# A change to a kernel

A Trainium2 kernel in raw Bass. Each change is traced through the code before it is run; then its result is given, and at the end why.

## The inputs

From the reference program:

~~~python
D_MODEL = 1024
BATCH = 1
SEQ = 1024
DEPTH = 2
GRID_W = 64
CTX_LEN = 256
HEAD_DIM = 64
ROPE_THETA = 10000.0
Q_BLOCK = 128
RMS_EPS = 1e-6
SUBLN_EPS = 1e-5
A_HEADS = D_MODEL // (2 * HEAD_DIM)
A_KV_HEADS = A_HEADS // 4
A_WIDTH = A_HEADS * HEAD_DIM
A_KV_WIDTH = A_KV_HEADS * HEAD_DIM
A_COLS = A_WIDTH + 2 * A_KV_WIDTH
B_HEADS = D_MODEL // (2 * HEAD_DIM)
B_WIDTH = B_HEADS * HEAD_DIM
RWKV_W_LORA = 64
RWKV_A_LORA = 64
RWKV_V_LORA = 32
RWKV_G_LORA = 128
RWKV_GN_EPS = 64e-5
DECAY_SCALE = math.exp(-0.5)
B_SPLITS = (B_WIDTH, 2 * B_WIDTH, 3 * B_WIDTH, 3 * B_WIDTH + RWKV_W_LORA,
            3 * B_WIDTH + RWKV_W_LORA + RWKV_A_LORA)
B_COLS = 3 * B_WIDTH + RWKV_W_LORA + RWKV_A_LORA + RWKV_G_LORA
EVEN_COLS = A_COLS + B_COLS
C_HEADS = D_MODEL // (2 * HEAD_DIM)
C_QK = C_HEADS * 2 * HEAD_DIM
ODD_COLS = 2 * C_QK + C_HEADS * 2 * HEAD_DIM
N_GROUPS = 4
EXPERTS_PER_GROUP = 8
N_EXPERTS = N_GROUPS * EXPERTS_PER_GROUP
TOP_K = 2
EXPERT_BLOCK = 128
~~~

The reference program's inputs, by name, type and shape:

~~~text
x: float32 [1, 1024, 1024]
c: float32 [1, 1024]
ctx: float32 [1, 256, 1024]
c_ctx: float32 [1024]
mod_w: float32 [2, 1024, 6144]
mod_b: float32 [2, 6144]
ev_w_in: float32 [1, 1024, 2560]
ev_w_out: float32 [1, 1024, 1024]
ev_q_gain: float32 [1, 64]
ev_k_gain: float32 [1, 64]
ev_mu_prev: float32 [1, 1792]
ev_mu_next: float32 [1, 1792]
ev_w0: float32 [1, 2, 512]
ev_w2: float32 [1, 2, 64, 512]
ev_a0: float32 [1, 2, 512]
ev_a2: float32 [1, 2, 64, 512]
ev_g2: float32 [1, 128, 512]
ev_k_k: float32 [1, 512]
ev_k_a: float32 [1, 512]
ev_r_k: float32 [1, 8, 64]
ev_gn_w: float32 [1, 512]
ev_gn_b: float32 [1, 512]
ev_v0: float32 [0, 512]
ev_v1: float32 [0, 512, 32]
ev_v2: float32 [0, 32, 512]
od_w_in: float32 [1, 1024, 3072]
od_w_out: float32 [1, 1024, 1024]
od_lq1: float32 [1, 64]
od_lk1: float32 [1, 64]
od_lq2: float32 [1, 64]
od_lk2: float32 [1, 64]
od_subln: float32 [1, 128]
moe_w_grp: float32 [2, 1024, 4]
moe_b_grp: float32 [2, 4]
moe_w_rt: float32 [2, 1024, 32]
moe_b_rt: float32 [2, 32]
moe_w_gate: float32 [2, 32, 1024, 512]
moe_w_up: float32 [2, 32, 1024, 512]
moe_w_down: float32 [2, 32, 512, 1024]
final_gain: float32 [1024]
~~~

## The kernel

This version passes the check below. Parts that the changes do not touch are left out, as marked.

~~~python
import math
from contextlib import ExitStack
import numpy as np
import concourse.bass as bass
from concourse import mybir
F32 = mybir.dt.float32
F32R = mybir.dt.float32r
U32 = mybir.dt.uint32
I32 = mybir.dt.int32
ALU = mybir.AluOpType
ACT = mybir.ActivationFunctionType
AX = mybir.AxisListType
ds = bass.ds
P = 128
D = 1024
KT = D // P
SEQ, CTX = 1024, 256
TOK = SEQ + CTX
NT = TOK // P
# ... lines 20 to 32 left out
NG, EPG, NE = 4, 8, 32
EH = D // 2
MODS = 6 * D
XG, XC = 4, D // 4
SHIFT1, SCALE1, GATE1, SHIFT2, SCALE2, GATE2 = range(6)
class Scope:
# ... lines 39 to 41 left out
    def sb(self, name, shape, dt=F32):
        return self.ctx.enter_context(self.nc.sbuf_tensor(f"{self.tag}_{name}", shape, dt))
    def ps(self, name, shape=(P, 512), dt=F32):
        return self.ctx.enter_context(self.nc.psum_tensor(f"{self.tag}_{name}", list(shape), dt))
    def sem(self, name):
        self.mine.append(self.nc.alloc_semaphore(f"{self.tag}_{name}"))
        return self.mine[-1]
# ... lines 49 to 52 left out
    def __init__(self, sem, base=0):
        self.sem, self.base, self.n = sem, base, 0
    def did(self, ins, by=1):
        ins.then_inc(self.sem, by)
        self.n += by
        return self.base + self.n
# ... lines 59 to 123 left out
def norm_phase(nc, sems, tag, d, layer, which, src, hT, ident_dram, rows_out=None, first=0):
    tiles = NT - first
    with ExitStack() as ctx:
        s = Scope(nc, ctx, sems, tag)
        ident = s.sb("ident", [P, P])
# ... lines 129 to 139 left out
        x_in = [s.sem(f"x_in{u}") for u in range(4)]
# ... lines 141 to 342 left out
def qk_phase(nc, sems, tag, d, projT, tiles, vrows, V, gains=None):
    with ExitStack() as ctx:
        s = Scope(nc, ctx, sems, tag)
        cos, sin = s.sb("cos", [P, SEQ]), s.sb("sin", [P, SEQ])
        ident, ones = s.sb("ident", [P, P]), s.sb("ones", [P, P])
# ... lines 348 to 359 left out
        x_in = [s.sem(f"x_in{u}") for u in range(2)]
# ... lines 361 to 366 left out
        NB = (NT + 3) // 4
# ... lines 368 to 381 left out
        with nc.Block() as block:
# ... lines 383 to 405 left out
            def x_seen(g_index, n):
                before = sum(npairs[:g_index])
                return 16 * (sum(a * b for a, b in zip(nsrc[:g_index], npairs[:g_index])) + (n - before + 1) * nsrc[g_index])
            @block.scalar
            def _(act):
# ... lines 411 to 422 left out
                def store(n, u, src, dst, g):
                    act.wait_ge(o_done, 2 + 2 * n + u + 1)
                    act.dma_start(dst, xn[:, u, :]).then_inc(o_out[u], 16)
# ... lines 426 to 448 left out
            def _(dve):
# ... lines 450 to 476 left out
                def add(n, u, src, dst, g):
# ... lines 478 to 482 left out
            def _(pool):
                pool.wait_ge(const_in, 16 * (8 if gains is not None else 4))
# ... lines 485 to 496 left out
def attn_phase(nc, sems, tag, d, qT, kT, k_tiles, kmap, V, out, units, pairs, q_from, diff):
# ... lines 498 to 519 left out
    with ExitStack() as ctx:
        s = Scope(nc, ctx, sems, tag)
        ident = s.sb("ident", [P, P])
# ... lines 523 to 541 left out
        with nc.Block() as block:
            @block.sync
            def _(sp):
                sp.dma_start(ident[:, :], d["ident"]).then_inc(const_in, 16)
                for i in range(pairs):
                    if i < k_tiles:
                        sp.dma_start(K[:, i, :], kT[i * P:(i + 1) * P, :]).then_inc(k_in[i], 16)
                    sp.dma_start(q[:, i, :], qT[i * P:(i + 1) * P, q_from:TOK]).then_inc(q_in[i], 16)
# ... lines 550 to 615 left out
            def _(dve):
                if diff:
# ... lines 618 to 623 left out
                    dve.sem_inc(lam_done, 1)
                    dve.wait_ge(lam_exp, 1)
                    dve.wait_ge(lam_step, st.did(nc.vector.tensor_tensor(lam[:, 5:6], lam[:, 3:4], lam[:, 2:3], ALU.subtract)))
                    dve.wait_ge(lam_step, st.did(nc.vector.tensor_scalar(lam[:, 6:7], lam[:, 5:6], LAMBDA_INIT, None, ALU.subtract)))
# ... lines 628 to 639 left out
                def combine(n):
# ... lines 641 to 648 left out
                    nc.vector.scalar_tensor_tensor(out=p[:, u, 0, 0:W], in0=p[:, u, 1, 0:W], scalar=mix[:, u:u + 1], in1=p[:, u, 0, 0:W],
                                                   op0=ALU.mult, op1=ALU.add).then_inc(mixed, 1)
# ... lines 651 to 710 left out
GAP = TOK + 1
# ... lines 712 to 717 left out
        self.sem, self.names, self.n = sem, names, 0
    def did(self, name, ins):
        assert self.names[self.n] == name, (self.names[self.n], name)
        self.n += 1
        ins.then_inc(self.sem, 1)
# ... lines 723 to 733 left out
    plan.did(tag, nc.vector.scalar_tensor_tensor(out=o, in0=x[:, 2:2 + GAP], scalar=mu[:, 1:2], in1=o, op0=ALU.mult, op1=ALU.add))
SHIFT_STEPS = ("0", "1", "2", "3", "")
def load_padded(sp, x, rows, sem):
    sp.dma_start(x[:, 1:1 + CTX], rows[:, 0:CTX]).then_inc(sem, 16)
    sp.dma_start(x[:, CTX + 2:GAP + 1], rows[:, CTX:TOK]).then_inc(sem, 16)
def one_column(ap):
    return ap.rearrange("(p o) -> p o", o=1)
def rwkv_shared_phase(nc, sems, d, projT, lora, gate):
    with ExitStack() as ctx:
# ... lines 743 to 746 left out
        zeroed, x_in, mu_in, out_done = (s.sem(n) for n in ("zeroed", "x_in", "mu_in", "out_done"))
        dv = Plan(s.sem("dve"), [f"{t}{i}" for t in ("lora", "gate") for i in SHIFT_STEPS])
        base = 3 * BW
        with nc.Block() as block:
# ... lines 751 to 761 left out
            def _(dve):
                dve.wait_ge(mu_in, 64)
                dve.wait_ge(x_in, 64)
# ... lines 765 to 767 left out
            def _(act):
# ... lines 769 to 771 left out
                dv.wait(act, "gate")
                nc.scalar.activation(gate[:, :], o[:, 1, :], ACT.Sigmoid).then_inc(out_done, 1)
                act.wait_ge(out_done, 3)
def rwkv_prep_phase(nc, sems, j, d, projT, lora, kr, bk, last, vflip, vtok, srk):
    with ExitStack() as ctx:
# ... lines 777 to 781 left out
        col = s.sb("col", [P, 8])
        ones, ident = s.sb("ones", [P, P]), s.sb("ident", [P, P])
# ... lines 784 to 792 left out
        zeroed, x_in, c_in, v_out = (s.sem(n) for n in ("zeroed", "x_in", "c_in", "v_out"))
# ... lines 794 to 800 left out
        with nc.Block() as block:
# ... lines 802 to 815 left out
            def _(sp):
                sp.wait_ge(zeroed, 3)
                for i in (2, 1, 0):
                    c0 = i * BW + j * P
                    for m, name in enumerate(("ev_mu_prev", "ev_mu_next")):
                        sp.dma_start(mu[:, i, m:m + 1], one_column(d[name][0, c0:c0 + P])).then_inc(x_in, 16)
# ... lines 822 to 825 left out
                for c, src in cols:
                    sp.dma_start(col[:, c:c + 1], one_column(src)).then_inc(c_in, 16)
# ... lines 828 to 832 left out
                sp.dma_start(ident[:, :], d["ident"]).then_inc(c_in, 16)
# ... lines 834 to 900 left out
            def _(dve):
                dve.wait_ge(x_in, 16 * 12)
# ... lines 903 to 945 left out
        self.sem, self.names, self.n = sem, names, 0
    def did(self, name, ins):
        assert self.names[self.n % len(self.names)] == name, (self.names[self.n % len(self.names)], name)
        self.n += 1
        ins.then_inc(self.sem, 1)
# ... lines 951 to 953 left out
def rwkv_scan_phase(nc, sems, j, d, kr, bk, last, vflip, yout):
    ROUNDS = NCK // 2
    CR = CTXCK // 2
    with ExitStack() as ctx:
        s = Scope(nc, ctx, sems, f"rs{j}")
        ident, levels = s.sb("ident", [P, P]), s.sb("levels", [P, 6, P])
# ... lines 960 to 973 left out
        c_in, zeroed, y_sum, y_out = (s.sem(n) for n in ("c_in", "zeroed", "y_sum", "y_out"))
# ... lines 975 to 1003 left out
        with nc.Block() as block:
            @block.sync
            def _(sp):
# ... lines 1007 to 1009 left out
                for h in range(2):
                    sp.dma_start(yout[:, (2 * j + h) * HD:(2 * j + h + 1) * HD].rearrange("(e t) v -> t e v", t=CK), y[h * CK:(h + 1) * CK, 0, :, :]).then_inc(y_out, 16)
                sp.wait_ge(y_out, 32)
# ... lines 1013 to 1054 left out
            def _(pe):
                pe.wait_ge(c_in, 64)
                def body(m, par, inv, seq, ctx_inv, ctx_seq):
# ... lines 1058 to 1089 left out
                    def turn_rows():
                        for g in GS:
                            if not (isinstance(m, int) and m == 0):
                                va.wait(pe, f"X5{g}", m - 1)
                            for dr in DIRS:
                                x = nc.tensor.transpose(bankY[g][:, dr * P:(dr + 1) * P], BK[:, g, dr, :, :].rearrange("p a t -> p (a t)"), ident[:, :])
                            pa.did(f"T{g}", x)
# ... lines 1097 to 1172 left out
            def _(act):
# ... lines 1174 to 1186 left out
                def body(m, par, inv, seq, ctx_inv, ctx_seq):
# ... lines 1188 to 1201 left out
                    def turned():
                        if not (isinstance(m, int) and m < 2):
                            pb.wait(act, "d11", m - 2)
                        for g in GS:
                            pa.wait(act, f"T{g}", m)
                            T = bankY[g][:, 0:256].rearrange("p (d t) -> p d t", d=2)
# ... lines 1208 to 1242 left out
            def _(dve):
# ... lines 1244 to 1308 left out
                nc.vector.tensor_tensor(y[:, 0, :, :], y[:, 0, :, :], y[:, 1, :, :], ALU.add).then_inc(y_sum, 1)
# ... lines 1310 to 1320 left out
def readout_phase(nc, sems, d, y, gate, vtok, srk, out):
    with ExitStack() as ctx:
# ... lines 1323 to 1330 left out
        x_in, o_out = [s.sem(f"x_in{u}") for u in range(2)], [s.sem(f"o_out{u}") for u in range(2)]
        US = range(2)
        dv = Rounds(s.sem("dve"), [f"{n}{u}" for n in ("sum", "mean", "cen", "var", "rs", "nrm", "add", "out") for u in US])
# ... lines 1334 to 1339 left out
        with nc.Block() as block:
            @block.sync
            def _(sp):
# ... lines 1343 to 1345 left out
                for u in US:
                    sp.sem_inc(o_out[u], 16)
                def store(i, m):
                    for u in US:
                        dv.wait(sp, f"out{u}", m)
                        sp.dma_start(out[ds(i * (2 * P) + u * P, P), AW:AW + BW], o[:, u, :]).then_inc(o_out[u], 16)
                def body(i, m, _c):
                    for u in US:
                        if not is0(m):
                            dv.wait(sp, f"cen{u}", m - 1)
                        sp.dma_start(x[:, u, :], y[ds(i * (2 * P) + u * P, P), :]).then_inc(x_in[u], 16)
# ... lines 1357 to 1363 left out
            def _(pool):
                pool.wait_ge(c_in, 48)
                def body(i, m, cond):
# ... lines 1367 to 1371 left out
                    for u in US:
                        if not is0(m):
                            dv.wait(pool, f"add{u}", m - 1)
# ... lines 1375 to 1405 left out
            def _(dve):
                nc.vector.memset(eps[:, :], GN_EPS).then_inc(eps_set, 1)
                def body(i, m, _c):
                    for u in US:
                        dve.wait_ge(x_in[u], 16 * m + 16)
# ... lines 1411 to 1429 left out
                    for u in US:
                        pp.wait(dve, f"g{u}", m)
                        dv.wait(dve, f"add{u}", m)
# ... lines 1433 to 1435 left out
def outproj_phase(nc, sems, tag, d, layer, o_dram, w_dram, src, dst, first=0, subln=None):
    LAMBDA_INIT = 0.8 - 0.6 * math.exp(-0.3)
    US = range(2)
    with ExitStack() as ctx:
        s = Scope(nc, ctx, sems, tag)
        ident = s.sb("ident", [P, P])
        w = s.sb("w", [P, 2, D])
        wh, wl = s.sb("wh", [P, KT, D], F32R), s.sb("wl", [P, KT, D], F32R)
        gate = s.sb("gate", [P, 2, D])
# ... lines 1445 to 1450 left out
        o_in, x_in, x_out = ([s.sem(f"{n}{u}") for u in US] for n in ("o_in", "x_in", "x_out"))
# ... lines 1452 to 1465 left out
        with nc.Block() as block:
            @block.sync
            def _(sp):
                sp.dma_start(ident[:, :], d["ident"]).then_inc(c_in, 16)
                for c in range(2):
                    sp.dma_start(gate[:, c, :], row_of(d["mods"][layer, c, GATE1 * D:(GATE1 + 1) * D])).then_inc(c_in, 16)
                if pre:
                    sp.dma_start(sub[:, :], row_of(subln)).then_inc(c_in, 16)
                def store(i, m):
                    for u in US:
                        dv.wait(sp, f"x1{u}", m)
                        sp.dma_start(dst[ds(i * (2 * P) + u * P, P), :], x[:, u, :]).then_inc(x_out[u], 16)
                def body(i, m, _c):
# ... lines 1479 to 1484 left out
                    for u in US:
                        if not is0(m):
                            sp.wait_ge(x_out[u], 16 * m)
                        sp.dma_start(x[:, u, :], src[ds(i * (2 * P) + u * P, P), :]).then_inc(x_in[u], 16)
# ... lines 1489 to 1572 left out
            def _(dve):
# ... lines 1574 to 1578 left out
                for k in range(KT):
                    dve.wait_ge(w_lead, k + 1)
                    nc.vector.tensor_tensor(wl[:, k, :], w[:, k % 2, :], wh[:, k, :].bitcast(F32), ALU.subtract).then_inc(w_rest, 1)
                def body(i, m, cond):
# ... lines 1583 to 1592 left out
                    for u in US:
                        for b in US:
                            ac.wait(dve, f"T{b}{u}", m)
                            at = (slice(None), u, slice(4 * b, 4 * b + 4), slice(None))
                            dv.did(f"lo{b}{u}", nc.vector.tensor_tensor(ol[at], tr[u][b][:, :].rearrange("p (k t) -> p k t", k=4), oh[at].bitcast(F32), ALU.subtract))
                    for u in US:
                        for b in US:
                            pp.wait(dve, f"o{b}{u}", m)
                            dv.did(f"g{b}{u}", nc.vector.tensor_tensor(t[:, u, b * 512:(b + 1) * 512], acc[u][b][:, :], gate[:, cond, b * 512:(b + 1) * 512], ALU.mult))
                        dve.wait_ge(x_in[u], 16 * m + 16)
                        for b in US:
                            dv.wait(dve, f"g{b}{u}", m)
                            dv.did(f"x{b}{u}", nc.vector.tensor_tensor(x[:, u, b * 512:(b + 1) * 512], t[:, u, b * 512:(b + 1) * 512], x[:, u, b * 512:(b + 1) * 512], ALU.add))
# ... lines 1606 to 1616 stand in the diff
        self.eng, self.sem, self.n = eng, sem, 0
    def did(self, ins):
        ins.then_inc(self.sem, 1)
        self.n += 1
        self.eng.wait_ge(self.sem, self.n)
def route_phase(nc, sems, tag, d, layer, hT, first, slot_dram, slots, gates, tok, table):
    T = NT - first
    TD = NG + NE
    with ExitStack() as ctx:
        s = Scope(nc, ctx, sems, tag)
        wr = s.sb("wr", [P, KT, TD])
        bias = s.sb("bias", [P, TD])
        ident, ones, before, iota = (s.sb(n, [P, P]) for n in ("ident", "ones", "before", "iota"))
        desc = s.sb("desc", [P, EPG])
        tokid = s.sb("tokid", [P, NT])
        zero, steps = s.sb("zero", [P, P]), s.sb("steps", [P, P])
        lgT = s.sb("lgT", [TD, TOK])
# ... lines 1634 to 1641 left out
        OH = s.sb("OH", [P, 2, T, NE])
        A = s.sb("A", [P, T, NE])
        tb = s.sb("tb", [P, T + 1, NE])
        rank = s.sb("rank", [P, T, NE])
        c32 = s.sb("c32", [P, 8, NE])
        cmp = s.sb("cmp", [P, NBT * NE])
        quad = s.sb("quad", [P, 1])
        sf = s.sb("sf", [P, 2, T])
        tf = s.sb("tf", [P, T_COLS])
        bo = s.sb("bo", [P, 2, NBT])
        back = s.sb("back", [NBT, BR])
# ... lines 1653 to 1658 left out
        a_done, rank_done, slots_done, zeroed, filled, scattered, back_in, back_t, chain, zsem = (s.sem(n) for n in (
            "a_done", "rank_done", "slots_done", "zeroed", "filled", "scattered", "back_in", "back_t", "chain", "zsem"))
# ... lines 1661 to 1663 left out
        with nc.Block() as block:
            @block.sync
            def _(sp):
# ... lines 1667 to 1669 left out
                sp.dma_start(ident[:, :], d["ident"]).then_inc(c_in, 16)
                sp.dma_start(ones[:, :], d["ones"]).then_inc(c_in, 16)
                sp.dma_start(before[:, :], d["before"]).then_inc(c_in, 16)
                sp.dma_start(iota[:, :], d["iota"]).then_inc(c_in, 16)
# ... lines 1674 to 1679 left out
                sp.dma_start(slot_dram.rearrange("(n p) o -> n (p o)", p=BR), zero[0:NBT, 0:BR]).then_inc(filled, 16)
                sp.wait_ge(scattered, 16 * 2 * T)
                sp.dma_start(back[:, :], slot_dram.rearrange("(n p) o -> n (p o)", p=BR)).then_inc(back_in, 16)
# ... lines 1683 to 1694 left out
            def _(pe):
# ... lines 1696 to 1705 left out
                pe.wait_ge(a_done, 1)
                rows = A[:, :, :].rearrange("p t e -> p (t e)")
                nc.tensor.matmul(bankR[:, 0:T * NE], before[:, :], rows, start=True, stop=True).then_inc(rank_done, 1)
                nc.tensor.matmul(acc[0][:, 0:T * NE], ones[:, :], rows, start=True, stop=True).then_inc(rank_done, 1)
                pe.wait_ge(spread_done, 1)
                nc.tensor.transpose(bankT[:, 0:NBT], back4[:, :, :].rearrange("n c t -> n (c t)"), ident[0:NBT, 0:NBT]).then_inc(back_t, 1)
# ... lines 1712 to 1721 left out
            def _(dve):
# ... lines 1723 to 1738 left out
                dve.sem_inc(exp_in, 1)
# ... lines 1740 to 1748 left out
                c.did(V.tensor_tensor(e8[:, 1, :, :], w8[:, 0, :, :], along(EM, EPG), ALU.subtract))
                dve.sem_inc(exp_in, 1)
                dve.wait_ge(exp_done, 2)
                for k, m in ((0, M1), (1, M2)):
# ... lines 1753 to 1755 left out
                    if k == 0:
                        c.did(V.scalar_tensor_tensor(out=e8[:, 1, :, :], in0=oh[:, 0, :, :], scalar=-2.0, in1=e8[:, 0, :, :], op0=ALU.mult, op1=ALU.add))
                    c.did(V.tensor_tensor(OH[:, k, :, :].rearrange("p t (g e) -> p t g e", e=EPG), group,
                                          oh[:, k, :, :].rearrange("p t (o e) -> p t o e", o=1).to_broadcast([P, T, NG, EPG]), ALU.mult))
                c.did(V.tensor_tensor(A[:, :, :], OH[:, 0, :, :], OH[:, 1, :, :], ALU.add))
                dve.sem_inc(a_done, 1)
                c.did(V.tensor_tensor(one(SUM), one(M1), one(M2), ALU.add))
# ... lines 1763 to 1768 left out
                for t in range(T):
                    c.did(V.tensor_tensor(tb[:, t + 1, :], tb[:, t, :], acc[0][:, t * NE:(t + 1) * NE], ALU.add))
                c.did(V.tensor_tensor(rank[:, :, :], bankR[:, 0:T * NE].rearrange("p (t e) -> p t e", e=NE), tb[:, 0:T, :], ALU.add))
                count = tb[:, T, :]
                NB, BST, KEY, POS, ORD, BO = range(6)
                col = lambda i: c32[:, i, :]
                def tally(out, left, right, op, a, b, weight=None):
                    m = cmp[:, 0:a * b].rearrange("p (a b) -> p a b", b=b)
                    c.did(V.tensor_tensor(m, left, right, op))
                    if weight is not None:
                        c.did(V.tensor_tensor(m, m, weight, ALU.mult))
                    c.did(V.reduce_sum(out, m, AX.X))
                rows_ = lambda z, a, b: z.rearrange("p (a o) -> p a o", o=1).to_broadcast([P, a, b])
# ... lines 1782 to 1787 stand in the diff
                c.did(V.tensor_scalar(col(ORD), col(POS), -1.0, 2.0 * NE - 1.0, ALU.mult, ALU.add))
                c.did(V.tensor_tensor(col(ORD), col(ORD), col(POS), ALU.min))
                tally(col(BST), cols_(col(ORD), NE, NE), rows_(col(ORD), NE, NE), ALU.is_lt, NE, NE, cols_(col(NB), NE, NE))
                c.did(V.tensor_scalar(col(BST), col(BST), float(BR), None, ALU.mult))
                c.did(V.tensor_tensor(rank[:, :, :], rank[:, :, :], cols_(col(BST), T, NE), ALU.add))
                for k in range(2):
                    m = cmp[:, 0:T * NE].rearrange("p (t e) -> p t e", e=NE)
                    c.did(V.tensor_tensor(m, rank[:, :, :], OH[:, k, :, :], ALU.mult))
                    c.did(V.reduce_sum(sf[:, k, :], m, AX.X))
                c.did(V.tensor_copy(slots[:, :, :], sf[:, :, :]))
                dve.sem_inc(slots_done, 1)
# ... lines 1799 to 1815 stand in the diff
                dve.wait_ge(back_t, 1)
                c.did(V.tensor_scalar(tokf[:, :], bankT[:, 0:NBT], quad[:, 0:1], None, ALU.add))
                c.did(V.tensor_copy(tok[:, :], tokf[:, :]))
def experts_phase(nc, sems, tag, d, layer, rows, yb, tok, table, fill):
# ... lines 1820 to 1826 stand in the diff
        w = s.sb("w", [P, WR * WCOLS])
        idx = s.sb("idx", [P, 2], U32)
        x = s.sb("x", [P, 2, XC])
        xT = s.sb("xT", [P, 2, 2, XG, BR])
        sg, a = s.sb("sg", [P, 2, HC]), s.sb("a", [P, 2, 2, P])
        aT = s.sb("aT", [P, 2, 2, 2, BR])
        y = s.sb("y", [P, 4, XC])
# ... lines 1834 to 1842 stand in the diff
        pieces = rows.rearrange("t (c n) -> (t c) n", c=XG)
        def load(eng, col, most, least=0):
            return eng.value_load(table[0:1, col], min_val=least, max_val=most)
        def quads(eng):
            return load(eng, slice(T_QUAD, T_QUAD + 1), MQ, 1)
        with nc.Block() as block:
            @block.sync
            def _(sp):
                sp.dma_start(ident[:, :], d["ident"]).then_inc(c_in, 16)
                def fetch(u, e, tiles, part):
                    if tiles is not None:
                        sp.wait_ge((h_done, h_done, y_done)[part], tiles)
                    name, at, kk, n = (("moe_w_gate", 0, KT, EH), ("moe_w_up", UP, KT, EH), ("moe_w_down", DOWN, HT, D))[part]
                    to = w[:, u * WCOLS + at:u * WCOLS + at + kk * n]
                    if part < 2:
                        sp.dma_start(to.rearrange("p (o k n) -> p o k n", o=1, n=n),
                                     d[name][layer].rearrange("e (p k) n -> p e k n", k=kk)[:, ds(e, 1), :, :]).then_inc(w_in[part][u], 16)
# ... lines 1860 to 1880 stand in the diff
                    for u in range(WR):
                        step(WR * i + u, u, True, (u - 1, i + 1) if u else (WR - 1, i))
# ... lines 1883 to 1894 stand in the diff
                n = quads(pool) * 2
                def gather(b, p):
                    nc.gpsimd.tensor_copy(idx[:, p:p + 1], tok[:, ds(b, 1)]).then_inc(idx_done, 1)
                    pool.wait_ge(idx_done, b + 1)
                    pool.sem_inc(go, 1)
# ... lines 1900 to 1935 stand in the diff
                        for g in range(4):
# ... lines 1937 to 1995 stand in the diff
                n = quads(dve)
                nc.vector.memset(a[0:2 * BR, :, :, :], 0.0).then_inc(a_blank, 1)
                def rows_turned(b, p):
                    dve.wait_ge(xtr, b + 1)
                    nc.vector.tensor_copy(xT[:, p, :, :, :].rearrange("p e c t -> p (e c t)"), bX[p][:, 0:2 * P]).then_inc(xT_done, 1)
                def product(b, p):
                    dve.wait_ge(sg_done, b + 1)
                    nc.vector.tensor_tensor(a[2 * BR:P, p, :, :], sg[2 * BR:P, p, :].rearrange("p (m h) -> p h m", h=2),
                                            bH[p][2 * BR:P, 0:HC].rearrange("p (m h) -> p h m", h=2), ALU.mult).then_inc(a_done, 1)
                def hidden_turned(b, p):
                    dve.wait_ge(atr, b + 1)
                    nc.vector.tensor_copy(aT[:, p, :, :, :].rearrange("p h g t -> p (h g t)"), bA[p][:, 0:4 * BR]).then_inc(aT_done, 1)
                def result(b, u, i):
                    dve.wait_ge(y_done, b + 1)
                    dve.wait_ge(y_out[u], 16 * i + 16)
# ... lines 2011 to 2027 stand in the diff
    with ExitStack() as ctx:
        s = Scope(nc, ctx, sems, tag)
        gate = s.sb("gate", [P, 2, D])
        fg, eps = s.sb("fg", [P, D]), s.sb("eps", [P, 1])
        idx = s.sb("idx", [P, 2, 2, 1], U32)
        yr = s.sb("yr", [P, 2, 2, D])
        x, t, sq = (s.sb(n, [P, 2, D]) for n in ("x", "t", "sq"))
        ss, sd, rs = (s.sb(n, [P, 2]) for n in ("ss", "sd", "rs"))
        gt = s.sb("gt", [P, 2, 2])
        c_in, eps_set = s.sem("c_in"), s.sem("eps_set")
        y_in, x_in, x_out = ([s.sem(f"{n}{u}") for u in US] for n in ("y_in", "x_in", "x_out"))
        po = Rounds(s.sem("pool"), [f"idx{u}" for u in US])
        dv = Rounds(s.sem("dve"), [f"{n}{u}" for u in US for n in ("g", "a", "b")] + [f"mod{u}" for u in US] + [f"x{u}" for u in US] + ([f"{n}{u}" for n in ("rs", "out") for u in US] if fin else []))
# ... lines 2041 to 2044 left out
        with nc.Block() as block:
            @block.sync
            def _(sp):
                for c in range(2):
                    sp.dma_start(gate[:, c, :], row_of(d["mods"][layer, c, GATE2 * D:(GATE2 + 1) * D])).then_inc(c_in, 16)
                if fin:
                    sp.dma_start(fg[:, :], row_of(final_gain)).then_inc(c_in, 16)
                def body(i, m, _c):
                    for u in US:
                        if not is0(m):
                            sp.wait_ge(x_out[u], 16 * m)
                        sp.dma_start(x[:, u, :], src[ds(i * (2 * P) + u * P, P), :]).then_inc(x_in[u], 16)
                pair_loop(sp, first, body)
            @block.gpsimd
            def _(pool):
                pool.wait_ge(c_in, 16 * (3 if fin else 2))
                def body(i, m, cond):
# ... lines 2062 to 2065 left out
                    for u in US:
# ... lines 2067 to 2069 left out
                        pool.sem_inc(go, 1)
                        for k in range(2):
                            nc.gpsimd.indirect_dma_start(yr[:, u, k, :], None, yb[:, :], bass.IndirectOffsetOnAxis(idx[:, u, k, :], 0)).then_inc(y_in[u], 16)
                pair_loop(pool, first, body)
            @block.vector
            def _(dve):
                nc.vector.memset(eps[:, :], RMS_EPS).then_inc(eps_set, 1)
                dve.wait_ge(c_in, 16 * (3 if fin else 2))
                def body(i, m, cond):
# ... lines 2079 to 2090 left out
                    for u in US:
                        dv.wait(dve, f"mod{u}", m)
                        dve.wait_ge(x_in[u], 16 * m + 16)
# ... lines 2094 to 2122 left out
def build(nc, d, out):
# ... lines 2124 to 2129 left out
    slot_dram, yb = dram("slot_dram", (NBT * BR, 1)), dram("yb_dram", (NBT * BR, D))
    sems = None
    def static(ctx, name, shape, dt=F32):
        return ctx.enter_context(nc.sbuf_tensor(name, shape, dt))
    def moe(layer, src_rows, dst, first, gain):
        with ExitStack() as ctx:
            T = NT - first
            slots, tok = static(ctx, f"slots{layer}", [P, 2, T], U32), static(ctx, f"tok{layer}", [P, NBT], U32)
            gates, table = static(ctx, f"gates{layer}", [P, 2, T]), static(ctx, f"table{layer}", [1, T_COLS], I32)
            with ExitStack() as inner:
                hT = static(inner, f"hT_moe{layer}", [P, KT, TOK])
                norm_phase(nc, sems, f"nb{layer}", d, layer, SHIFT2, src_rows, hT, d["ident"], rows_out=h, first=first)
                route_phase(nc, sems, f"rt{layer}", d, layer, hT, first, slot_dram, slots, gates, tok, table)
            experts_phase(nc, sems, f"ex{layer}", d, layer, h, yb, tok, table, fill=layer == 0)
            combine_phase(nc, sems, f"cb{layer}", d, layer, yb, src_rows, dst, slots, gates, first, gain)
    mods_phase(nc, sems, d, x0)
    with ExitStack() as ctx:
        hT = static(ctx, "hT0", [P, KT, TOK], F32R), static(ctx, "hT0_rest", [P, KT, TOK], F32R)
        norm_phase(nc, sems, "n0", d, 0, SHIFT1, x0, hT, d["ident"])
        proj_phase(nc, sems, "p0", d["ev_w_in"][0], hT, projT)
    with ExitStack() as ctx:
        V = static(ctx, "V0", [P, NT, AKW])
# ... lines 2152 to 2154 left out
    with ExitStack() as ctx:
        lora, gate = static(ctx, "lora", [P, GAP]), static(ctx, "gate", [P, GAP])
        vtok, srk = static(ctx, "vtok", [P, NT, BW]), static(ctx, "srk", [P, NT, BH])
        rwkv_shared_phase(nc, sems, d, projT, lora, gate)
# ... lines 2159 to 2164 left out
        readout_phase(nc, sems, d, y, gate, vtok, srk, o)
    outproj_phase(nc, sems, "o0", d, 0, o, d["ev_w_out"][0], x0, x1)
    moe(0, x1, x2, 0, None)
    with ExitStack() as ctx:
        hT = static(ctx, "hT1", [P, KT, TOK], F32R), static(ctx, "hT1_rest", [P, KT, TOK], F32R)
        norm_phase(nc, sems, "n1", d, 1, SHIFT1, x2, hT, d["ident"])
        proj_phase(nc, sems, "p1", d["od_w_in"][0], hT, projT)
    with ExitStack() as ctx:
        V = static(ctx, "V1", [P, NT, D])
# ... lines 2174 to 2182 left out
def shape_constants():
# ... lines 2184 to 2204 left out
    return {
# ... lines 2206 to 2216 left out
        "iota": np.tile(p[None], (P, 1)).astype(f),
# ... lines 2218 to 2241 left out
~~~

## The check

Each version is built for the chip and then run in the instruction-level simulator with its race detector on. The run must end, and the outputs must be finite and agree with the reference within bounds. A version can fail by a data race, a semaphore race, a deadlock, NaN or inf, wrong values, a read of memory that it has not written, or a refusal by the build. The simulator fills memory that was never written with NaN and refuses most reads of bytes that still belong to an earlier tile. The race detector takes semaphore waits and drains, with what follows from them, as order. Queue order serves between TensorE's matmuls and transposes, except in the row-tile case below; on another engine it does not order a compute instruction's write after an earlier compute instruction's read, whatever the distance. It also counts as data races, when nothing orders them, two engines on one PSUM bank and 32-partition quadrant, reads included; two matmuls from different row tiles of one tiling mode into one bank and quadrant; and two Pool instructions in which different Q7 cores both read or both write the same 16 partitions, the cores being counted from each operand's start partition. A wait on an engine's compute instruction covers its earlier compute instructions. Most reads of SBUF or PSUM bytes last written under another tensor's name are refused, padding included.

## Change 1, to the kernel above

~~~diff
--- before.py
+++ after.py
@@ -1606,11 +1606,11 @@
                 pair_loop(dve, first, body)
 BR = 32
 CAP = TOK // BR
-NBM = (2 * TOK + NE * (BR - 1)) // BR
+NBM = 2 * TOK // BR + NE
 NBT = NBM + 4
-MQ = (NBM + 2) // 4
+MQ = (NBM + 1) // 4
 WR = 3
-T_QUAD, T_EXP, T_PEND, T_CODE = 0, 1, 1 + NE, 1 + 2 * NE
+T_QUAD, T_EXP, T_PEND, T_NB, T_CODE = 0, 1, 1 + NE, 1 + 2 * NE, 1 + 3 * NE
 T_COLS = T_CODE + NBT
 class Chain:
     def __init__(self, eng, sem):
@@ -1782,6 +1782,7 @@
                 cols_ = lambda z, a, b: z.rearrange("p (o b) -> p o b", o=1).to_broadcast([P, a, b])
                 c.did(V.tensor_scalar(steps[:, 0:CAP], iota[:, 0:CAP], float(BR), None, ALU.mult))
                 tally(col(NB), rows_(count, NE, CAP), cols_(steps[:, 0:CAP], NE, CAP), ALU.is_gt, NE, CAP)
+                c.did(V.tensor_scalar(col(NB), col(NB), 1.0, None, ALU.max))
                 c.did(V.scalar_tensor_tensor(out=col(KEY), in0=count, scalar=-float(NE), in1=iota[:, 0:NE], op0=ALU.mult, op1=ALU.add))
                 tally(col(POS), cols_(col(KEY), NE, NE), rows_(col(KEY), NE, NE), ALU.is_lt, NE, NE)
                 c.did(V.tensor_scalar(col(POS), col(POS), 2.0, None, ALU.mult))
@@ -1799,17 +1800,16 @@
                 tally(col(BO), cols_(col(ORD), NE, NE), rows_(iota[:, 0:NE], NE, NE), ALU.is_le, NE, NE, cols_(col(NB), NE, NE))
                 tally(tf[:, T_EXP:T_EXP + NE], cols_(col(ORD), NE, NE), rows_(iota[:, 0:NE], NE, NE), ALU.is_equal, NE, NE, cols_(iota[:, 0:NE], NE, NE))
                 c.did(V.tensor_copy(tf[:, T_PEND:T_PEND + NE], col(BO)))
-                c.did(V.tensor_scalar(steps[:, 0:MQ], iota[:, 1:MQ + 1], 4.0, -2.0, ALU.mult, ALU.add))
+                c.did(V.tensor_copy(tf[:, T_NB:T_NB + 1], col(BO)[:, 0:1]))
+                c.did(V.tensor_tensor(tf[:, T_NB + 1:T_NB + NE], col(BO)[:, 1:NE], col(BO)[:, 0:NE - 1], ALU.subtract))
+                c.did(V.tensor_scalar(steps[:, 0:MQ], iota[:, 1:MQ + 1], 4.0, -1.0, ALU.mult, ALU.add))
                 tally(tf[:, T_QUAD:T_QUAD + 1], rows_(col(BO)[:, NE - 1:NE], 1, MQ), cols_(steps[:, 0:MQ], 1, MQ), ALU.is_ge, 1, MQ)
                 tally(bo[:, 0, :], cols_(col(BO), NBT, NE), rows_(iota[:, 0:NBT], NBT, NE), ALU.is_le, NBT, NE)
                 c.did(V.tensor_scalar(bo[:, 0, :], bo[:, 0, :], float(NE - 1), None, ALU.min))
                 q = NE // WR + 1
                 c.did(V.tensor_scalar(steps[:, 0:q], iota[:, 1:q + 1], float(WR), None, ALU.mult))
                 tally(bo[:, 1, :], rows_(bo[:, 0, :], NBT, q), cols_(steps[:, 0:q], NBT, q), ALU.is_ge, NBT, q)
-                c.did(V.scalar_tensor_tensor(out=bo[:, 1, :], in0=bo[:, 1, :], scalar=-float(WR), in1=bo[:, 0, :], op0=ALU.mult, op1=ALU.add))
-                code = tf[:, T_CODE:T_CODE + NBT]
-                c.did(V.tensor_scalar(code, bo[:, 0, :], float(WR), float(WR), ALU.mult, ALU.add))
-                c.did(V.tensor_tensor(code, bo[:, 1, :], code, ALU.add))
+                c.did(V.scalar_tensor_tensor(out=tf[:, T_CODE:T_CODE + NBT], in0=bo[:, 1, :], scalar=-float(WR), in1=bo[:, 0, :], op0=ALU.mult, op1=ALU.add))
                 c.did(V.tensor_copy(table[:, :], tf[0:1, :]))
                 dve.wait_ge(back_in, 16)
                 nc.vector.tensor_scalar(back4[:, :, :], back[:, :].rearrange("n (o t) -> n o t", o=1).to_broadcast([NBT, XG, BR]), float(XG), None, ALU.mult).then_inc(spread_done, 1)
@@ -1820,7 +1820,7 @@
     WCOLS = 2 * KT * EH + (EH // P) * D
     UP, DOWN = KT * EH, 2 * KT * EH
     HT, HC = EH // P, EH // 2
-    PAR = range(2)
+    PAR, FOUR = range(2), range(4)
     with ExitStack() as ctx:
         s = Scope(nc, ctx, sems, tag)
         ident = s.sb("ident", [P, P])
@@ -1834,9 +1834,9 @@
         zero = s.sb("zero", [P, XC])
         bH, bX, bA, bY = ([s.ps(f"{n}{u}") for u in PAR] for n in ("bH", "bX", "bA", "bY"))
         c_in, idx_done, xtr, xT_done = (s.sem(n) for n in ("c_in", "idx_done", "xtr", "xT_done"))
-        x_in, y_out = [s.sem(f"x_in{u}") for u in PAR], [s.sem(f"y_out{u}") for u in range(4)]
+        x_in, y_out = [s.sem(f"x_in{u}") for u in PAR], [s.sem(f"y_out{u}") for u in FOUR]
         w_in = [[s.sem(f"w_in{part}{u}") for u in range(WR)] for part in ("gate", "up", "down")]
-        w_ready = [s.sem(f"w_ready_{part}") for part in ("gate", "up", "down")]
+        w_seen, w_hidden, w_down = s.sem("w_seen"), s.sem("w_hidden"), s.sem("w_down")
         h_done, sg_done, a_done, atr, aT_done, y_done, ye_done = (s.sem(n) for n in (
             "h_done", "sg_done", "a_done", "atr", "aT_done", "y_done", "ye_done"))
         go, filled, zeroed, ended, a_blank = (s.sem(n) for n in ("go", "filled", "zeroed", "ended", "a_blank"))
@@ -1860,21 +1860,26 @@
                     else:
                         sp.dma_start(to.rearrange("p (o g n) -> p o g n", o=1, g=2),
                                      d[name][layer].rearrange("e (g p h) n -> p e g (h n)", g=2, h=2)[:, ds(e, 1), :, :]).then_inc(w_in[part][u], 16)
-                def arrived(u, times, part):
+                def arrived(u, times, part, blocks):
                     sp.wait_ge(w_in[part][u], 16 * times)
-                    sp.sem_inc(w_ready[part], 1)
+                    sp.sem_inc(w_seen, 1)
+                    if part:
+                        with sp.Fori(0, blocks):
+                            sp.sem_inc((w_hidden, w_down)[part - 1], 1)
                 def step(o, u, free, before):
                     e = load(sp, ds(o + T_EXP, 1), NE - 1)
                     tiles = load(sp, ds(o + (T_PEND - WR), 1), NBM, 1) if free else None
+                    if before is not None:
+                        blocks = load(sp, ds(o + (T_NB - 1), 1), CAP, 1)
                     for part in range(3):
                         fetch(u, e, tiles, part)
                         if before is not None:
-                            arrived(*before, part)
+                            arrived(*before, part, blocks)
                 for o in range(WR):
                     step(o, o, False, (o - 1, 1) if o else None)
                 if fill:
                     sp.wait_ge(zeroed, 1)
-                    n = quads(sp) * 4 + 1
+                    n = quads(sp) * 4 + 2
                     with sp.Fori(n, NBT) as i:
                         sp.dma_start(yb[ds(i * BR, BR), :].rearrange("t (c n) -> c t n", c=XG), zero[:, :]).then_inc(filled, 16)
                 with sp.Fori(1, NE // WR) as i:
@@ -1883,12 +1888,16 @@
                 left = NE % WR
                 for u in range(left):
                     step(NE - left + u, u, True, (u - 1, NE // WR + 1) if u else (WR - 1, NE // WR))
+                blocks = load(sp, slice(T_NB + NE - 1, T_NB + NE), CAP, 1)
                 for part in range(3):
-                    arrived((NE - 1) % WR, (NE - 1) // WR + 1, part)
+                    arrived((NE - 1) % WR, (NE - 1) // WR + 1, part, blocks)
+                for sem in (w_hidden, w_down):
+                    sp.sem_inc(sem, 4)
                 if fill:
                     with sp.Fori(0, n) as i:
                         sp.sem_inc(filled, 16)
                     sp.wait_ge(filled, 16 * NBT)
+                    sp.sem_inc(ended, 1)
             @block.gpsimd
             def _(pool):
                 nc.gpsimd.memset(zero[:, :], 0.0).then_inc(zeroed, 1)
@@ -1900,36 +1909,41 @@
                     nc.gpsimd.indirect_dma_start(x[:, p, :], None, pieces, bass.IndirectOffsetOnAxis(idx[:, p:p + 1], 0)).then_inc(x_in[p], 16)
                 gather(0, 0)
                 gather(1, 1)
-                pool.wait_ge(xtr, 1)
-                gather(2, 0)
+                for b in (2, 3):
+                    pool.wait_ge(xtr, b - 1)
+                    gather(b, b % 2)
                 with pool.Fori(0, n) as i:
                     for u in PAR:
-                        pool.wait_ge(xtr, 2 * i + u + 2)
-                        gather(2 * i + u + 3, 1 - u)
+                        pool.wait_ge(xtr, 2 * i + u + 3)
+                        gather(2 * i + u + 4, u)
             @block.tensor
             def _(pe):
                 pe.wait_ge(c_in, 16)
                 pe.wait_ge(a_blank, 1)
-                n = quads(pe) * 2
-                def turn_rows(p, landed, b=None):
-                    pe.wait_ge(x_in[p], 16 * landed)
-                    if b is not None:
-                        pe.wait_ge(a_done, b + 1)
+                n = quads(pe)
+                slot = [pe.alloc_register(f"{tag}_slot{u}") for u in FOUR]
+                def look(b, u):
+                    pe.reg_load(slot[u], table[0:1, ds(b + T_CODE, 1)])
+                def turn_rows(p):
                     for e in range(2):
                         for g in range(4):
                             at = e * P + g * BR
                             t = nc.tensor.matmul(bX[p][g * BR:(g + 1) * BR, e * P:(e + 1) * P], x[:, p, at:at + BR], ident[:, :], start=True, stop=True)
                     t.then_inc(xtr, 1)
-                def place(b):
-                    code = load(pe, ds(b + T_CODE, 1), WR * (NE + 1) - 1, WR)
-                    return code // WR, code % WR
-                def hidden(p, u):
+                def turn_hidden(p):
+                    for h in range(2):
+                        for g in range(4):
+                            t = nc.tensor.matmul(bA[p][g * BR:(g + 1) * BR, h * 2 * BR:(h + 1) * 2 * BR], a[:, p, h, g * BR:(g + 1) * BR], ident[:, 2 * BR:P], start=True, stop=True)
+                    t.then_inc(atr, 1)
+                def hidden(p, u, following=None):
                     for c in range(XG):
                         for e in range(2):
                             for g in range(4):
                                 at = u * WCOLS + (0, UP)[g // 2] + (2 * c + e) * EH + g % 2 * HC
                                 m = nc.tensor.matmul(bH[p][g * BR:(g + 1) * BR, 0:HC], xT[:, p, e, c, :], w[:, at:at + HC],
                                                      start=c == 0 and e == 0, stop=c == XG - 1 and e == 1)
+                        if c == 1 and following is not None:
+                            look(*following)
                     m.then_inc(h_done, 1)
                 def down(p, u):
                     for k in range(HT):
@@ -1937,59 +1951,66 @@
                             at = u * WCOLS + DOWN + k * D + g * XC
                             m = nc.tensor.matmul(bY[p][g * BR:(g + 1) * BR, 0:XC], aT[:, p, k % 2, k // 2, :], w[:, at:at + XC], start=k == 0, stop=k == HT - 1)
                     m.then_inc(y_done, 1)
-                def turn_hidden(p):
-                    for h in range(2):
-                        for g in range(4):
-                            t = nc.tensor.matmul(bA[p][g * BR:(g + 1) * BR, h * 2 * BR:(h + 1) * 2 * BR], a[:, p, h, g * BR:(g + 1) * BR], ident[:, 2 * BR:P], start=True, stop=True)
-                    t.then_inc(atr, 1)
-                def block_down(b, p):
-                    need, slot = place(b)
-                    pe.wait_ge(w_ready[2], need)
-                    pe.wait_ge(aT_done, b + 1)
-                    for u in range(WR):
-                        with pe.If(slot == u):
-                            down(p, u)
-                turn_rows(0, 1)
-                turn_rows(1, 1)
-                pe.wait_ge(w_ready[0], 1)
-                pe.wait_ge(w_ready[1], 1)
+                def block_hidden(b, u, following):
+                    pe.wait_ge(w_hidden, b + 1)
+                    for v in range(WR):
+                        with pe.If_eq(slot[u], v):
+                            hidden(u % 2, v, following)
+                def block_down(b, u):
+                    pe.wait_ge(w_down, b + 1)
+                    for v in range(WR):
+                        with pe.If_eq(slot[u], v):
+                            down(u % 2, v)
+                for b in FOUR:
+                    look(b, b)
+                for p in PAR:
+                    pe.wait_ge(x_in[p], 16)
+                    turn_rows(p)
                 pe.wait_ge(xT_done, 1)
-                hidden(0, 0)
-                turn_rows(0, 2, 0)
+                block_hidden(0, 0, None)
+                pe.wait_ge(x_in[0], 32)
+                turn_rows(0)
+                pe.wait_ge(xT_done, 2)
+                block_hidden(1, 1, None)
+                pe.wait_ge(x_in[1], 32)
+                pe.wait_ge(a_done, 1)
+                turn_rows(1)
                 turn_hidden(0)
                 with pe.Fori(0, n) as i:
-                    for q in PAR:
-                        b, p = 2 * i + q + 1, 1 - q
-                        need, slot = place(b)
-                        for part in range(2):
-                            pe.wait_ge(w_ready[part], need)
-                        pe.wait_ge(xT_done, b + 1)
-                        for u in range(WR):
-                            with pe.If(slot == u):
-                                hidden(p, u)
-                        block_down(b - 1, 1 - p)
-                        turn_rows(p, i + q + 2, b)
-                        turn_hidden(p)
-                block_down(2 * n, 0)
+                    for q in FOUR:
+                        b, u = 4 * i + q + 2, (q + 2) % 4
+                        block_hidden(b, u, (b + 1, (u + 1) % 4))
+                        pe.wait_ge(x_in[u % 2], 32 * i + (q // 2 * 16 + 48))
+                        pe.wait_ge(a_done, b)
+                        turn_rows(u % 2)
+                        turn_hidden(1 - u % 2)
+                        block_down(b - 2, q)
+                pe.wait_ge(a_done, 4 * n + 2)
+                turn_hidden(1)
+                block_down(4 * n, 0)
+                pe.wait_ge(aT_done, 4 * n + 2)
+                block_down(4 * n + 1, 1)
             @block.scalar
             def _(act):
                 n = quads(act)
                 def gated(b, p):
                     act.wait_ge(h_done, b + 1)
                     nc.scalar.activation(sg[2 * BR:P, p, :], bH[p][0:2 * BR, 0:HC], ACT.Silu).then_inc(sg_done, 1)
-                def store(b, p):
+                def store(b, u):
                     act.wait_ge(ye_done, b + 1)
-                    act.dma_start(yb[ds(b * BR, BR), :].rearrange("t (c n) -> c t n", c=XG), y[:, p, :]).then_inc(y_out[p], 16)
-                for u in range(4):
+                    act.dma_start(yb[ds(b * BR, BR), :].rearrange("t (c n) -> c t n", c=XG), y[:, u, :]).then_inc(y_out[u], 16)
+                for u in FOUR:
                     act.sem_inc(y_out[u], 16)
-                gated(0, 0)
+                for b in PAR:
+                    gated(b, b)
                 with act.Fori(0, n) as i:
-                    for u in range(4):
-                        gated(4 * i + u + 1, (u + 1) % 2)
+                    for u in FOUR:
+                        gated(4 * i + u + 2, u % 2)
                         store(4 * i + u, u)
-                store(4 * n, 0)
-                for u in range(4):
-                    act.wait_ge(y_out[u], 16 * n + (16 if u else 32))
+                for u in PAR:
+                    store(4 * n + u, u)
+                for u in FOUR:
+                    act.wait_ge(y_out[u], 16 * n + (16 if u > 1 else 32))
                     act.sem_inc(ended, 1)
             @block.vector
             def _(dve):
@@ -2011,17 +2032,21 @@
                     nc.vector.tensor_copy(y[:, u, :], bY[u % 2][:, 0:XC]).then_inc(ye_done, 1)
                 rows_turned(0, 0)
                 rows_turned(1, 1)
+                rows_turned(2, 0)
                 product(0, 0)
                 hidden_turned(0, 0)
-                rows_turned(2, 0)
+                rows_turned(3, 1)
+                product(1, 1)
                 with dve.Fori(0, n) as i:
-                    for u in range(4):
-                        b, p = 4 * i + u + 1, (u + 1) % 2
+                    for u in FOUR:
+                        b, p = 4 * i + u + 2, u % 2
+                        hidden_turned(b - 1, 1 - p)
+                        rows_turned(b + 2, p)
                         product(b, p)
-                        hidden_turned(b, p)
-                        rows_turned(b + 2, p)
-                        result(b - 1, u, i)
+                        result(b - 2, u, i)
+                hidden_turned(4 * n + 1, 1)
                 result(4 * n, 0, n)
+                result(4 * n + 1, 1, n)
 def combine_phase(nc, sems, tag, d, layer, yb, src, dst, slots, gates, first=0, final_gain=None):
     US = range(2)
     fin = final_gain is not None
~~~

### Trace

1. Hunks in order.
 - Constants: NBM 111→112, NBT 115→116, MQ stays 28, T_NB table columns added.
 - Route: NB is clamped to at least 1, `tf[T_NB..]` is written, the quad threshold becomes 4j-1, and the code is the bare slot number.
 - Semaphores: `w_ready` gives way to `w_seen`, `w_hidden`, `w_down`.
 - SP: per-block increments, fill start 4n+2, +4 padding, one more `ended`.
 - Pool: gathers run up to block 4n+3.
 - PE: hidden runs two blocks ahead of down, with slot registers and `look`.
 - Act and DVE: prologue of two blocks, epilogue of two results.

2. Sizes. NBM = 2560//32 + 32 = 112. With k empty experts the blocks number at most k + (3552-31k)/32 = 111 + k/32, below 112 for k<32. NBT = 116, so the transpose takes 116 partitions with `ident[0:NBT, 0:NBT]`, and `zero[0:NBT]` fits in 128. T_CODE = 97 and T_COLS = 213. Columns 0, 1-32, 33-64, 65 with 66-96, and 97-212 of `tf` are all written before `tensor_copy(table, tf[0:1])`. No unwritten column is copied.

3. Quads: n = number of j with 4j-1 ≤ N = floor((N+1)/4), so 4n-1 ≤ N ≤ 4n+2. The blocks processed are 0..4n+1, which covers N. The maximum n is 113//4 = 28, matching MQ. N ≥ 32 gives n ≥ 8, so `least=1` holds.

4. Bounds at n=28. The last gather is 2·55+1+4 = 115 < 116. The last `look` is block 114, column 211 < 213. The last store is block 113, inside yb. The fill runs from 114 to 115, disjoint from the Act stores. `filled` collects 116-n' by DMA and n' by `sem_inc`, the 16·NBT waited for.

5. T_NB semantics. BO is inclusive in sorted order, so `BO[j]-BO[j-1]` is the j-th expert's blocks, from 1 to CAP = 40. `ds(o + (T_NB - 1), 1)` reads expert o-1, the `before` expert. The BST and POS tallies come after the clamp or do not use NB, so placement is consistent. An empty expert gets a block whose slot rows are never selected by combine.

6. SP load counts. The loop gives i = 1..9, then steps 30 and 31. For i=1, u=0, `before` is (2,1): slot 2 was loaded once. At i=9, u=2 it is (1,10): one initial load plus nine. Step 30 uses (2,10), step 31 uses (0,11), and the tail uses (1,11): slot 1 had 1+9+1 loads. All agree.

7. Does each w_hidden wait prove the weights? SP waits for gate, then up, then increments w_hidden by that expert's block count. SP alone increments it, so value b+1 comes only after block b's expert arrived. Padding needs at most 4n+2 ≤ N+3, and SP supplies N+4. Same for w_down.

8. Can SP and PE lock? Take hidden(b), b the first block of expert X. SP must pass step X's down fetch, `y_done >= PEND[X-3]`. PEND[X-3] = b - nb(X-2) - nb(X-1) ≤ b-2 thanks to the clamp. PE has issued down(b-3) before hidden(b), giving y_done = b-2. Step X+1 then needs h_done ≥ PEND[X-2] ≤ b-1, and h_done is b. For down(c) with c in X, SP needs y_done ≥ PEND[X-2] ≤ c-1, and y_done is c. The first experts load without waits; block 3 as expert 3 needs y_done ≥ 1, and down(0) occurs in trip b=2. No cycle appears.

9. Removed wait: `xT_done >= b+1` before hidden in the loop. DVE runs rows_turned(b+1) before product(b-1). The previous PE trip waited `a_done >= b-1`, covering rows_turned(b). At b=2 the prologue's `a_done >= 1` is product(0), after `rows_turned(2, 0)`. At b=3, a_done ≥ 2 is product(1), after `rows_turned(3, 1)`. At b=4n+1 the same holds.

10. Overwrites in PSUM.
 - bX: turn_rows of block b+2 follows a_done ≥ b, covering rows_turned(b). Blocks 2 and 3 follow xT_done 1 and 2.
 - bH: hidden(b) follows a_done ≥ b-1, meaning product(b-2), which itself waited for sg_done; Act and DVE reads both precede.
 - bA: turn_hidden(b-1) follows a_done ≥ b, after hidden_turned(b-2), so b-3 was read.
 - bY: down(b-2) follows product(b-1), after result(b-4). The last down waits `aT_done >= 4n+2`, which follows result(4n-1).
 Every bank handover has a wait.

11. Removed `aT_done` wait before down: a_done ≥ b puts product(b-1) after hidden_turned(b-2), so aT is ready. At down(4n), a_done ≥ 4n+2 covers hidden_turned(4n).

12. SBUF overwrites.
 - xT[p]: rows_turned(b+2) waits xtr ≥ b+3, issued after hidden(b); the Trainium skill's TensorE page says matmuls complete in program order.
 - a[p]: product(b) follows hidden_turned(b-1), atr ≥ b, covering turn_hidden(b-2).
 - aT: hidden_turned(b-1) waits atr ≥ b, after down(b-3).
 - sg: gated(b) waits h_done b+1, behind a_done ≥ b-1.
 - x and idx: gather(b) waits xtr ≥ b-1, after x_in for block b-2 was seen.

13. x_in values: trip b turns block b+2. q=0 is block 4i+4, the (2i+3)th on p=0, 32i+48. q=3 is block 4i+7, the (2i+4)th, 32i+64. Both match the formula.

14. Slot registers. In trip b, `look` loads block b+1 into slot (u+1)%4, last used by down(b-3), issued in the previous trip. down(b-2) uses another register, and the If chain tests slot[u], untouched. Slots 0 and 1 hold blocks 4n and 4n+1 at the end; trip 4n+1 overwrites only slot 2. Prologue loads cover 0..3.

15. DVE/Act cycle: DVE trip b needs turn_hidden(b-1), turn_rows for b+2, gated(b), then down(b-2). PE trip b needs only product(b-1) and gather(b+2), freed by xtr ≥ b+1. Act gated(b) follows store(b-3), whose result is in DVE trip b-1. This closes. y_out: u=0,1 have n+1 stores, 16n+32; u=2,3 have 16n+16.

16. `ended` is incremented by SP and Act; no printed wait reads it. `w_seen` likewise, so no ambiguous wait arises. Nested `Fori` on SP and `reg_load`, `If_eq` are builder forms whose register budget is unprinted; nothing printed refuses them.

17. No fault was found. The riskiest access is hidden(b) reading xT without its own wait, closed by `pe.wait_ge(a_done, b)` in the preceding trip with rows_turned ahead of product on DVE. The expected outcome is a pass, with the builder forms the main residue.

Verdict before the run: it passes the check (chance of passing: 80 in 100).

### Result

The version passed the check. It also gave the right result on a Trainium2 chip.

## Why change 1 passed

A near version deadlocked:

~~~text
DeadlockException: Deadlock detected!
simulate(): machine quiescent with 7 timeline(s) still parked — deadlock:
  The program has branches, so an instruction said to be still to come may never run.
  Core 0: PE is stuck at I-23532 (CompareAndBranch, just before kernel.py:1940): ex0_w_hidden (Sem119) is 97 and must be >= 98. Everything found on this core that adds to it has run; SP I-22494 (EventSemaphore) is the last in program order.
[cut]
~~~

From that version to this one:

~~~diff
--- before.py
+++ after.py
@@ -1837,5 +1837,5 @@
         x_in, y_out = [s.sem(f"x_in{u}") for u in PAR], [s.sem(f"y_out{u}") for u in FOUR]
         w_in = [[s.sem(f"w_in{part}{u}") for u in range(WR)] for part in ("gate", "up", "down")]
-        w_hidden, w_down = s.sem("w_hidden"), s.sem("w_down")
+        w_seen, w_hidden, w_down = s.sem("w_seen"), s.sem("w_hidden"), s.sem("w_down")
         h_done, sg_done, a_done, atr, aT_done, y_done, ye_done = (s.sem(n) for n in (
             "h_done", "sg_done", "a_done", "atr", "aT_done", "y_done", "ye_done"))
@@ -1863,4 +1863,5 @@
                 def arrived(u, times, part, blocks):
                     sp.wait_ge(w_in[part][u], 16 * times)
+                    sp.sem_inc(w_seen, 1)
                     if part:
                         with sp.Fori(0, blocks):
@@ -1891,4 +1892,6 @@
                 for part in range(3):
                     arrived((NE - 1) % WR, (NE - 1) // WR + 1, part, blocks)
+                for sem in (w_hidden, w_down):
+                    sp.sem_inc(sem, 4)
                 if fill:
                     with sp.Fori(0, n) as i:
~~~

The delicate place is the block count. PE does not run N blocks, where N is the sum of `NB`. It runs blocks 0 to 4n+1, where n is the number of thresholds 4j-1 not above N, so 4n+2 can reach N+3. In `arrived`, SP adds to `w_hidden` and `w_down` once per real block, N in all. PE waits for `w_hidden` at b+1 and for `w_down` at b+1, at most 4n+2. The line that closes the gap is `sp.sem_inc(sem, 4)` over both semaphores, which brings each to N+4.

The near version lacks it. Its message gives `w_hidden` as 97 with 98 needed and says that everything found that adds to it has run. That fits N = 97: n = floor(98/4) = 24, the last block is 4·24+1 = 97, and it waits for 98. The padding raises the total to 101. Had PE passed that point, `w_down` would likely have fallen short in the same way (not run).

The padded block reads weights already resident, and its rows of `yb` are not chosen by combine.

The deciding rule is that a per-block semaphore's total must reach the consumer's last wait after its trip count is rounded up. It comes from the code, and the message confirms it.

The trace in hindsight. The forecast was right. Step 7 decided it: "Padding needs at most 4n+2 ≤ N+3, and SP supplies N+4." Step 3 gave the rounding behind it, and the near run shows that gap at N = 97.

Recounted, the slot, `x_in`, `y_out` and load counts hold. Step 15 is false where it says PE trip b "needs only product(b-1) and gather(b+2)": the trip also waits for `w_hidden` ≥ b+1 and `w_down` ≥ b-1. Steps 7 and 8 cover those waits, so the verdict stands.

Step 16 left the register budget and the builder forms open; the pass settles both for this kernel.

To carry over. When a per-group wait becomes a per-block semaphore, compare the producer's total with the consumer's last wait after its loop count is rounded up, and check that some increment covers the surplus blocks.
